# A change to a kernel

A Trainium2 kernel in Tile. Each change is traced through the code before it is run; then its result is given, and at the end why.

## The inputs

From the reference program:

~~~python
D_MODEL = 1024
BATCH = 1
SEQ = 512
DEPTH = 2
GRID_W = 64
CTX_LEN = 256
N_BRANCH = 4
BRANCH_W = 512
Q_BLOCK = 128
ROPE_THETA = 10000.0
NEG_INF = -1e30
LN_EPS = 1e-5
RMS_EPS = 1e-6
MLA_HEADS = 8
MLA_Q_RANK = 256
MLA_KV_RANK = 128
MLA_NOPE = 64
MLA_ROPE = 32
MLA_V = 64
MLA_SCALE = (MLA_NOPE + MLA_ROPE) ** -0.5
RWKV_HEADS = 8
RWKV_HEAD = 64
RWKV_W = RWKV_HEADS * RWKV_HEAD
RWKV_W_LORA = 64
RWKV_A_LORA = 64
RWKV_G_LORA = 128
RWKV_GN_EPS = 64e-5
GQA_HEADS = 8
GQA_KV_HEADS = 2
GQA_HEAD = 64
GQA_SCALE = GQA_HEAD ** -0.5
WIN_HEADS = 8
WIN_KV_HEADS = 2
WIN_HEAD = 64
WINDOW = 128
WIN_SCALE = WIN_HEAD ** -0.5
PEER_HEADS = 8
PEER_N_KEYS = 128
PEER_EXPERTS = PEER_N_KEYS * PEER_N_KEYS
PEER_TOPK = 16
PEER_DQ = 128
PEER_BLOCK = 128
DEEPNORM_ALPHA = (2 * DEPTH) ** 0.25
DEEPNORM_BETA = (8 * DEPTH) ** -0.25
MLA_IN = MLA_Q_RANK + MLA_KV_RANK + MLA_ROPE
RWKV_IN = 3 * RWKV_W + 2 * RWKV_W_LORA + 2 * RWKV_A_LORA + RWKV_G_LORA
GATE_IN = N_BRANCH * D_MODEL
~~~

The reference program's inputs, by name, type and shape:

~~~text
x: float32 [1, 512, 1024]
c: float32 [1, 1024]
ctx: float32 [1, 256, 1024]
c_ctx: float32 [1024]
ada_w: float32 [2, 1024, 6144]
ada_b: float32 [2, 6144]
w_in: float32 [2, 1024, 7968]
mla_q_norm: float32 [2, 256]
mla_kv_norm: float32 [2, 128]
mla_w_uq: float32 [2, 256, 768]
mla_w_ukv: float32 [2, 128, 1024]
rwkv_mu: float32 [2, 2, 1920]
rwkv_w0: float32 [2, 2, 512]
rwkv_w2: float32 [2, 2, 64, 512]
rwkv_a0: float32 [2, 2, 512]
rwkv_a2: float32 [2, 2, 64, 512]
rwkv_g2: float32 [2, 128, 512]
rwkv_k_k: float32 [2, 512]
rwkv_k_a: float32 [2, 512]
rwkv_r_k: float32 [2, 8, 64]
rwkv_ln_g: float32 [2, 512]
rwkv_ln_b: float32 [2, 512]
gqa_q_norm: float32 [2, 64]
gqa_k_norm: float32 [2, 64]
win_sink: float32 [2, 8]
w_branch: float32 [2, 4, 512, 1024]
w_out: float32 [2, 1024, 1024]
ln1_g: float32 [2, 1024]
ln1_b: float32 [2, 1024]
peer_wq: float32 [2, 1024, 1024]
peer_keys: float32 [2, 8, 2, 128, 64]
peer_u: float32 [2, 16384, 1024]
peer_v: float32 [2, 16384, 1024]
ln2_g: float32 [2, 1024]
ln2_b: float32 [2, 1024]
~~~

## The kernel

This version passes the check below. Parts that the changes do not touch are left out, as marked.

~~~python
import math
from contextlib import ExitStack
import concourse.bass as bass
import concourse.tile as tile
from concourse import mybir
from concourse._compat import with_exitstack
F32 = mybir.dt.float32
F32R = mybir.dt.float32r
BF = mybir.dt.bfloat16
U32 = mybir.dt.uint32
AF = mybir.ActivationFunctionType
OP = mybir.AluOpType
AX = mybir.AxisListType
PSUM = bass.MemoryType.PSUM
DRAM = bass.MemoryType.DRAM
P = 128
D = 1024
DC = 8
TL = 512
TC = 256
T = TL + TC
# ... lines 22 to 32 left out
NE = 128
GT = 32
GATHER = (1, 1)
LAG = 24
# ... lines 37 to 41 left out
C_ID, C_ONE, C_IND, C_GMF, C_GMB, C_WMP, C_WMN, C_IOTA, C_SMF = [i * 128 for i in range(9)]
# ... lines 43 to 52 left out
def tile_backbone(ctx: ExitStack, tc: tile.TileContext, I, out, taps=None, upto=99):
    nc = tc.nc
    sy, ac, ve, gp, pe = nc.sync, nc.scalar, nc.vector, nc.gpsimd, nc.tensor
    cnt = [0]
    def nm(s):
        cnt[0] += 1
        return f"{s}_{cnt[0]}"
# ... lines 60 to 64 left out
        if taps is not None and name in taps:
# ... lines 66 to 83 left out
    iota = cst[:, C_IOTA:C_IOTA + P]
# ... lines 85 to 115 left out
    gdr = dram.tile([24, P, NE, GT], F32, name="gdr")
    ascr = dram.tile([NE, P, T], F32, name="ascr")
# ... lines 118 to 124 left out
    def split(pool, src, shape, tag, bufs=None, heng=None, leng=None):
        kw = {} if bufs is None else {"bufs": bufs}
        H = pool.tile(shape, F32R, name=nm(tag + "H"), tag=tag + "H", **kw)
        L = pool.tile(shape, F32R, name=nm(tag + "L"), tag=tag + "L", **kw)
        splitH(heng or ac, H, src)
        (leng or ve).tensor_tensor(L, src, H.bitcast(F32), op=OP.subtract)
        return H, L
    def mm_acc(outs, lhs, rhs, nk):
        for k in range(nk):
            lH, lL = lhs(k)
            rH, rL = rhs(k)
            for a, (lw, rw) in enumerate(((lH, rH), (lH, rL), (lL, rH))):
                for o, lo, hi in outs:
                    pe.matmul(o, lw, rw[:, lo:hi], start=(k == 0 and a == 0), stop=(k == nk - 1 and a == 2))
    def c3(x):
        return x.rearrange("p (c t) -> p c t", t=CH)
    def tr(o, i, n=P):
        pe.transpose(o, i, ident[:n, :n])
    wp = ctx.enter_context(tp(name="wp", bufs=2))
    def view(t, shape):
        if len(shape) == 2:
            return t[:, :shape[1]]
        return t[:, :shape[1] * shape[2]].rearrange("p (a b) -> p a b", b=shape[2])
    def wraw(src, shape, ring=None, bufs=None):
        raw = view((ring or wp).tile([P, 1024], F32, name=nm("wr"), tag="wr", bufs=bufs), shape)
# ... lines 150 to 152 left out
    def wtile(src, shape, pool=None, ring=None):
        pool = pool or wp
        raw = wraw(src, shape, ring)
        H = view(pool.tile([P, 1024], F32R, name=nm("wH"), tag="wH"), shape)
        L = view(pool.tile([P, 1024], F32R, name=nm("wL"), tag="wL"), shape)
        with tc.high_priority():
            ac.copy(H, raw)
            lsplit[0] = ve.tensor_tensor(L, raw, H.bitcast(F32), op=OP.subtract)
        return H, L
    lsplit = [None]
    sc32 = cons.tile([P, DC, 32], F32, name="sc32")
    ve.memset(sc32, 0.0)
    def ada_round(l, r, ps, sb, ring=None):
# ... lines 166 to 176 left out
        pt = ps.tile([P, 512], F32, name="pl")
# ... lines 178 to 191 left out
        ps = es.enter_context(tp(name="adaps", bufs=2, space=PSUM))
# ... lines 193 to 200 left out
        sl, sc = ExitStack(), ExitStack()
        pl = sl.enter_context(tp(name=f"xlat{l}", bufs=1, side="right"))
        pc = sc.enter_context(tp(name=f"xctx{l}", bufs=1, side="right"))
        return sl, sc, [[p.tile([P, DC, n], F32R, name=nm("X")) for _ in range(2)] for p, n in ((pl, TL), (pc, TC))]
    xlat, xctx, X = xtiles(0)
    for l in range(DEPTH):
        last = l == DEPTH - 1
        TN = TL if last else T
        NB = TN // P
        src_x = I["xc"] if l == 0 else xscr
        (XLH, XLL), (XCH, XCL) = X
        with xlat:
            T3B = 12
            with xctx, ExitStack() as e1:
# ... lines 215 to 244 left out
                with ExitStack() as er:
# ... lines 246 to 259 left out
                    def feature(f, m):
                        W = wload(I["w_rwkv"][l, f], [P, DC, P])
                        pw = psw.tile([P, 1024], F32, name="pw")
# ... lines 263 to 277 left out
                        pw = psw.tile([P, 1024], F32, name="pw")
# ... lines 279 to 353 left out
                        pb = psw.tile([P, 1024], F32, name="pw")
# ... lines 355 to 360 left out
                        pv = psw.tile([P, 1024], F32, name="pw")
# ... lines 362 to 373 left out
                    for hp in range(4):
# ... lines 375 to 384 left out
                        late = [lambda v=v, hp=hp: values(hp, v), prepare(hp, r, k, v, kk, rt)]
# ... lines 386 to 424 left out
                def rope(dst, x, b, nh, hd):
# ... lines 426 to 432 left out
                    t4 = t2.rearrange("p h (i two) -> p h i two", two=2)
# ... lines 434 to 437 left out
                def latent(nat):
                    st = s1.tile([P, 6, 2], F32, name="mst")
# ... lines 440 to 464 left out
                def heads(br, nat):
                    ac.dma_start(vscr[br], nat[:, :, 640:768])
                    if br == 0:
                        st = s1.tile([P, 6, 10], F32, name="gst")
# ... lines 469 to 487 left out
                        pw = psw.tile([P, 1024], F32, name="pw")
# ... lines 489 to 497 left out
                def gate_chunk(f, lat, cx, pp, dst):
                    W = wload(I["w_gate"][l, f], [P, DC, P])
                    pw = pp.tile([P, 1024], F32, name="pw")
# ... lines 501 to 529 left out
            with ExitStack() as e2:
                rw = e2.enter_context(tp(name=f"rw{l}", bufs=1))
                psw = e2.enter_context(tp(name=f"s2w{l}", bufs=2, space=PSUM))
                psg = e2.enter_context(tp(name=f"s2g{l}", bufs=1, space=PSUM))
# ... lines 534 to 538 left out
                NDb = rw.tile([P, 32, 32], F32, name="ND")
# ... lines 540 to 548 left out
                class Halves:
# ... lines 550 to 555 left out
                    def load(self, rows, src, first):
                        t = self.t[(0 if first else 1) ^ self.d][rows]
                        if self.d:
                            sy.dma_start(t, src(6, 12) if first else src(0, 6))
                        elif first:
                            sy.dma_start(t[:, 0:4], src(8, 12))
                            sy.dma_start(t[:, 4:6], src(0, 2))
                        else:
                            sy.dma_start(t, src(2, 8))
# ... lines 565 to 576 left out
                def rwkv_pair(hp, loaded):
                    AR, BK, UV = loaded
                    PCs = [pcs[:, hp, d, :] for d in range(2)]
                    X = rw.tile([P, 32, 32], F32, name=nm("X"), tag="X", bufs=1)
# ... lines 581 to 583 left out
                    for d in range(2):
                        for q in (range(3), (2, 1, 0))[d]:
                            pg = psw.tile([P, 1024], F32, name="pw")
# ... lines 587 to 599 left out
                    W = rw.tile([P, 32, 32], F32, name=nm("W"), tag="W", bufs=1)
# ... lines 601 to 636 left out
                    pz = psw.tile([P, 1024], F32, name="pw")
# ... lines 638 to 646 left out
                    po = psw.tile([P, 1024], F32, name="pw")
# ... lines 648 to 659 left out
                    for s in range(NCH):
# ... lines 661 to 663 left out
                        pt = psg.tile([P, 512], F32, name="pg")
# ... lines 665 to 671 left out
                            p0s = psw.tile([P, 2, 512], F32, name="pw", tag="pw")
# ... lines 673 to 678 left out
                        pu = psc.tile([P, 512], F32, name="pc")
# ... lines 680 to 704 left out
                            py = psw.tile([P, 2, 512], F32, name="pw", tag="pw")
# ... lines 706 to 727 left out
                    nb = NB
# ... lines 729 to 742 left out
                    pt = psw.tile([P, 1024], F32, name="pw")
# ... lines 744 to 750 left out
                    pg2 = psw.tile([P, 1024], F32, name="pw")
# ... lines 752 to 756 left out
                def gate_lat(f):
                    H, L = wtile(I["w_gate"][l, f], [P, DC, P])
# ... lines 759 to 781 left out
        LH = [(0, TN // 2), (TN // 2, TN)]
        def dh(n):
            return [(0, 256), (256, n)] if n > 512 else [(0, n)]
        def mean_mm(pm, z, c, lo, hi):
            pe.matmul(pm[:, :hi - lo], ones, z[:, c, lo:hi], start=(c == 0), stop=(c == DC - 1))
        def fold(pool, go, bo, m, kshift, kscale):
            G2 = pool.tile([P, DC, 2], F32, name=nm("G2"), tag="G2")
            B2 = pool.tile([P, DC, 2], F32, name=nm("B2"), tag="B2")
            sc = m[:, kscale * 8:kscale * 8 + 8, :]
# ... lines 791 to 794 left out
        def layer_norm(pool, psv, pm, z, lo, hi, go, bo, dst, GB=None, dests=None, nat=None):
            n = hi - lo
            nb = n // P
# ... lines 798 to 808 left out
            st = pool.tile([P, 8], F32, name=nm("lnst"), tag="lnst", bufs=2)[:, :2 * nb]
# ... lines 810 to 816 left out
            for c in range(DC):
                zc = z[:, c, lo:hi]
                ve.tensor_tensor(zc, zc, pr[:, :n], op=OP.mult)
                if GB is not None:
                    h = lt("hx")
                    for a, b, s in segs(lo, hi):
                        H, L = dests(c, a, b, s)
# ... lines 824 to 828 left out
                    if nat is not None:
                        for b0, t in nat:
                            if lo <= b0 < hi:
                                pt = psv.tile([P, 512], F32, name="pv")
# ... lines 833 to 836 left out
        def gather(rows, tab, ix):
            gp.indirect_dma_start(out=rows, out_offset=None, in_=tab,
                                  in_offset=bass.IndirectOffsetOnAxis(ap=ix, axis=0))
        NY = GATHER[l]
        ND = NB - NY
        TD = ND * P
        NG = TD // GT
        with ExitStack() as ep:
            bigp = ep.enter_context(tp(name=f"big{l}", bufs=1))
            gat = ep.enter_context(tp(name=f"gat{l}", bufs=1))
            def big():
                return bigp.tile([P, DC * TN], F32, name=nm("big"), tag="big")
            gix = [gat.tile([P, P], U32, name=f"gix{y}") for y in range(NY)]
            gcw = [gat.tile([P, P], F32, name=f"gcw{y}") for y in range(NY)]
            hn = [gat.tile([P, D], F32, name=f"hn{y}") for y in range(NY)]
            acc = big().rearrange("p (c t) -> p c t", c=DC)
            with ExitStack() as e3:
# ... lines 854 to 860 left out
                def merge(i, first, Y, ps=None):
                    YH, YL = Y
                    for dp in range(DC // 2):
                        H, L = wtile(I["w_branch"][l, i, dp], [P, 8, P])
# ... lines 865 to 881 left out
                def attend(pool, q, kx, vx, scale, h, o, o0, ranges, masks, sink):
# ... lines 883 to 885 left out
                    S = psw.tile([P, 1024], F32, name="pw")
# ... lines 887 to 904 left out
                    pt = pool.tile([P, T], F32, name=nm("pt"), tag="pt", bufs=3)
# ... lines 906 to 920 left out
                def branch(bi, pool, qget, kget, vget, scale, window, sinks):
                    YH, YL = ytiles()
                    for hp in range(4):
                        for lo, hi, s in streams_l:
                            o = pso.tile([P, 512], F32, name="po")
                            for b in range(lo // P, hi // P):
                                for h in (2 * hp, 2 * hp + 1):
# ... lines 928 to 930 left out
                                    elif window:
# ... lines 932 to 934 left out
                                        if b > 0:
                                            masks.append((512 - nl, wmp))
                                        if b < 3:
                                            masks.append((512 - P, wmn))
                                    else:
                                        rg = [(0, 0, TL), (512, TL, TC)]
                                    attend(pool, qget(h, b), kget(h), vget(h), scale, h, o, b * P - lo, rg, masks,
                                           None if sinks is None else sinks[:, h:h + 1])
                            ac.copy(YH[:, hp, lo:hi], o[:, :hi - lo])
                            ve.tensor_tensor(YL[:, hp, lo:hi], o[:, :hi - lo], YH[:, hp, lo:hi].bitcast(F32),
                                             op=OP.subtract)
                    if taps is not None and f"y{bi}{l}" in taps:
                        tap(f"y{bi}{l}", YH.bitcast(F32))
                    return YH, YL
                yraw = yp.tile([P, 4, TN], F32, name=nm("yraw"), tag="YH")
                YB = ytiles()
                for hp in range(4):
                    ac.dma_start(yraw[:, hp, :], ybscr[:, hp, :TN])
                    ac.copy(YB[0][:, hp, :], yraw[:, hp, :])
                    ve.tensor_tensor(YB[1][:, hp, :], yraw[:, hp, :], YB[0][:, hp, :].bitcast(F32), op=OP.subtract)
                with ExitStack() as em:
                    ml = em.enter_context(tp(name=f"ml{l}", bufs=1))
                    qT = ml.tile([P, 8, TN], F32, name="qT")
                    kT = ml.tile([P, 8, T], F32, name="kT")
                    vm = ml.tile([P, 6, 512], F32, name="vm")
                    with ExitStack() as em2:
# ... lines 961 to 965 left out
                        sy.dma_start(dT, mlascr)
                        sy.dma_start(uq, I["w_uq"][l].rearrange("(c p) n -> p c n", p=P))
                        sy.dma_start(ukv, I["w_ukv"][l])
                        sy.dma_start(kr, krscr)
                        for b in range(6):
                            ts = slice(b * P, (b + 1) * P)
                            for nme in ("q", "k") if b < NB else ("k",):
                                pw = psw.tile([P, 1024], F32, name="pw")
                                x = m2.tile([P, 8, 96], F32, name=nm("xqk"), tag="xqk", bufs=2)
                                if nme == "q":
# ... lines 976 to 980 left out
                                    if b < 4:
                                        ac.copy(x[:, :, :64], p3[:, :, :64])
# ... lines 983 to 987 left out
                                        ve.tensor_tensor(t1, p3[:, :, 64:], cos.unsqueeze(1).to_broadcast([P, 8, 32]),
                                                         op=OP.mult)
                                        x4 = p3[:, :, 64:].rearrange("p h (i two) -> p h i two", two=2)
                                        t4 = t2.rearrange("p h (i two) -> p h i two", two=2)
                                        for j in range(2):
                                            ve.tensor_tensor(t4[:, :, :, j], x4[:, :, :, 1 - j],
                                                             sin[:, :, j].unsqueeze(1).to_broadcast([P, 8, 16]),
                                                             op=OP.mult)
                                        ve.tensor_tensor(x[:, :, 64:], t1, t2, op=OP.add)
                                    else:
                                        ac.copy(x, p3)
                                else:
# ... lines 1000 to 1002 left out
                                    ac.copy(x[:, :, :64], p3[:, :, :64])
                                    gp.tensor_copy(x[:, :, 64:], kr[:, b:b + 1, :].to_broadcast([P, 8, 32]))
                                    ve.tensor_copy(vm[:, b, :].rearrange("p (h d) -> p h d", d=64), p3[:, :, 64:])
                                dst = qT if nme == "q" else kT
                                for h0 in (0, 4):
                                    pt = pst.tile([P, 512], F32, name="ptp")
                                    for j in range(4):
                                        tr(pt[:96, j * P:(j + 1) * P], x[:, h0 + j, :])
                                    ac.copy(dst[:96, h0:h0 + 4, ts], pt[:96].rearrange("p (j t) -> p j t", t=P))
# ... lines 1012 to 1015 left out
                with ExitStack() as em:
                    at = em.enter_context(tp(name=f"at2{l}", bufs=1))
                    prev, pi = YA, 0
                    for br in range(2):
                        gq = em.enter_context(tp(name=f"gq{br}{l}", bufs=1))
                        qg = gq.tile([P, 4, TN], F32, name="qg")
                        kg = gq.tile([P, 2, T], F32, name="kg")
                        vg = gq.tile([P, 6, P], F32, name="vg")
                        sy.dma_start(qg, qscr[br][:, :, :TN])
                        sy.dma_start(kg, kscr[br])
                        sy.dma_start(vg, vscr[br])
# ... lines 1027 to 1038 left out
            ring = ep.enter_context(tp(name=f"ring{l}", bufs=4))
            with ExitStack() as eh:
                hp_ = eh.enter_context(tp(name=f"hp{l}", bufs=1, side="right"))
                HH = hp_.tile([P, DC, TN], F32R, name="HH")
                HL = hp_.tile([P, DC, TN], F32R, name="HL")
                with ExitStack() as e4:
# ... lines 1045 to 1049 left out
                    AH = o4.tile([P, DC, TN], F32R, name="AH")
                    AL = o4.tile([P, DC, TN], F32R, name="AL")
                    z = acc
                    for dc in range(DC):
                        ac.copy(AH[:, dc, :], acc[:, dc, :])
                        ve.tensor_tensor(AL[:, dc, :], acc[:, dc, :], AH[:, dc, :].bitcast(F32), op=OP.subtract)
                    gth = o4.tile([P, DC, 2], F32, name="gth")
                    ve.tensor_scalar(gth, mods[l][:, 16:24, :], 0.5 / ALPHA, None, op0=OP.mult)
                    GB = fold(o4, V_LN1G, V_LN1B, mods[l], 3, 4)
                    for lo, hi in LH:
                        pm = psm.tile([P, 512], F32, name="pm")
                        for dc in range(DC):
                            H, L = wtile(I["w_out"][l, dc], [P, DC, P])
                            xr = o4.tile([P, TN // 2], F32, name=nm("xr"), tag="xr", bufs=3)
                            ac.dma_start(xr, src_x[:, dc, lo:hi])
                            pw = psw.tile([P, 512], F32, name="pw")
                            mm_acc([(pw[:, :hi - lo], lo, hi)],
                                   lambda k: (H[:, k, :], L[:, k, :]), lambda k: (AH[:, k, :], AL[:, k, :]), DC)
                            for a, b, s in segs(lo, hi):
                                ve.scalar_tensor_tensor(z[:, dc, a:b], pw[:, a - lo:b - lo], gth[:, dc, s:s + 1],
                                                        xr[:, a - lo:b - lo], op0=OP.mult, op1=OP.add)
                            mean_mm(pm, z, dc, lo, hi)
                        layer_norm(o4, psv, pm, z, lo, hi, V_LN1G, V_LN1B, xmscr, GB,
                                   lambda c, a, b, s: (HH[:, c, a:b], HL[:, c, a:b]),
                                   [((ND + y) * P, hn[y]) for y in range(NY)])
                tap(f"xm{l}", xmscr[:, :, :TN])
                if upto < 6:
                    return
                with ExitStack() as e5:
                    t5 = e5.enter_context(tp(name=f"t5{l}", bufs=1))
                    u5 = e5.enter_context(tp(name=f"u5{l}", bufs=1))
                    x5 = e5.enter_context(tp(name=f"x5{l}", bufs=1))
                    psu = e5.enter_context(tp(name=f"t5u{l}", bufs=4, space=PSUM))
                    pss = e5.enter_context(tp(name=f"t5s{l}", bufs=2, space=PSUM))
                    psg = e5.enter_context(tp(name=f"t5g{l}", bufs=2, space=PSUM))
                    V16 = t5.tile([P, NB, 8, 2, 16], F32, name="V16")
# ... lines 1086 to 1119 stand in the diff
                        ve.tensor_tensor(cand[:, :, 16:72].rearrange("p h (a b) -> p h a b", b=8),
                                         v1[:, :, 1:8].unsqueeze(3).to_broadcast([P, 8, 7, 8]),
# ... lines 1122 to 1127 stand in the diff
                            x, v, ix = cand[:, h, :], best[:, h, :], pos[:, h, :]
                            x2 = t5.tile([P, P], F32, name=nm("sc2"), tag="sc2", bufs=3)
                            ve.max(v[:, 0:8], x)
                            ve.match_replace(x2[:, :80], v[:, 0:8], x, -3.0e38)
# ... lines 1132 to 1139 stand in the diff
                        ve.tensor_scalar(cu, pos, 7, None, op0=OP.bitwise_and)
                        rf, cf, t9, af, bf = st("rf"), st("cf"), st("t9"), st("af"), st("bf")
                        ve.tensor_copy(rf, ru)
# ... lines 1143 to 1231 stand in the diff
            if upto < 7:
                return
            acc = big().rearrange("p (c t) -> p c t", c=DC)
            stay = TD <= 384
            GV = 4
            an = ep.enter_context(tp(name=f"an{l}", bufs=1))
            gth = an.tile([P, DC, 2], F32, name="gth2")
            ve.tensor_scalar(gth, mods[l][:, 40:48, :], 1.0 / ALPHA, None, op0=OP.mult)
            def residual(c, lo, hi, src, pool, bufs=None):
                xr = pool.tile([P, 512], F32, name=nm("xr"), tag="xr", bufs=bufs)[:, :hi - lo]
                sy.dma_start(xr, xmscr[:, c, lo:hi])
                for a, b, s in segs(lo, hi):
                    ve.scalar_tensor_tensor(acc[:, c, a:b], src[:, a - lo:b - lo], gth[:, c, s:s + 1],
                                            xr[:, a - lo:b - lo], op0=OP.mult, op1=OP.add)
            accn = [an.tile([P, D], F32, name=f"accn{y}") for y in range(NY)]
            def norm_psum():
                return (ep.enter_context(tp(name=f"n7m{l}", bufs=2, space=PSUM)),
                        ep.enter_context(tp(name=f"n7v{l}", bufs=2, space=PSUM)))
            if not stay:
                psm, psn = norm_psum()
            with ExitStack() as e6:
                x6 = e6.enter_context(tp(name=f"x6{l}", bufs=1))
                x6v = e6.enter_context(tp(name=f"x6s{l}", bufs=2 if stay else 6))
                psv = e6.enter_context(tp(name=f"x6v{l}", bufs=1 if stay else 4, space=PSUM))
                vtab = I["peer_v"].rearrange("l i j d -> (l i j) d")
                feed = [(j, y) for j in range(NE) for y in range(-1, NY)]
                ready = []
                def fetch():
                    if not feed:
                        return
                    j, y = feed.pop(0)
                    raw = ring.tile([P, D], F32, name=nm("vr"), tag="wr")
                    if y < 0:
                        sy.dma_start(raw, I["peer_v"][l][:, j, :])
                    else:
                        gather(raw, vtab, gix[y][:, j:j + 1])
                    ready.append(raw)
                def vload(j):
                    pool = wp if j % (2 if stay else 4) == 0 else x6v
                    raw = ready.pop(0)
                    H = pool.tile([P, D], F32R, name=nm("wH"), tag="wH")
                    L = pool.tile([P, D], F32R, name=nm("wL"), tag="wL")
                    ac.copy(H, raw)
                    return raw, H, L
                def vrest(raw, H, L):
                    ve.tensor_tensor(L, raw, H.bitcast(F32), op=OP.subtract)
                    fetch()
                    return H, L
                def chosen(j):
                    for y in range(NY):
                        rows = ready.pop(0)
                        if j == 0:
                            ve.tensor_scalar(accn[y], rows, gcw[y][:, 0:1], None, op0=OP.mult)
                        else:
                            ve.scalar_tensor_tensor(accn[y], rows, gcw[y][:, j:j + 1], accn[y],
                                                    op0=OP.mult, op1=OP.add)
                        fetch()
                NGR = NE // GV
                GA, AT = {}, {}
                def loadg(g):
                    if g < NGR:
                        GA[g] = x6.tile([P, NG, GV, GT], F32, name=nm("Gt"), tag="Gt", bufs=2)
                        sy.dma_start(GA[g], gdr[0:NG, :, GV * g:GV * g + GV, :].rearrange("b p j t -> p b j t"))
                def loada(h):
                    if h < NE // 2:
                        AT[h] = x6.tile([P, 2, TD], F32, name=nm("at"), tag="at", bufs=3)
                        sy.dma_start(AT[h], ascr[2 * h:2 * h + 2, :, :TD].rearrange("j p t -> p j t"))
                CC, VV = {}, {}
                def aux(j):
                    g, jj = j // GV, j % GV
                    def a0():
                        if jj == 0:
                            CC[g] = [x6.tile([P, GV, TD], F32R, name=nm(n), tag=n, bufs=2) for n in ("CH", "CL")]
                        VV[j] = vload(j)
                        at = AT[j // 2][:, j % 2]
                        ve.tensor_tensor(at.rearrange("p (b t) -> p b t", t=GT),
                                         at.rearrange("p (b t) -> p b t", t=GT), GA[g][:, :, jj, :], op=OP.mult)
                        if jj == GV - 1:
                            loadg(g + 2)
                    def a1():
                        ac.copy(CC[g][0][:, jj], AT[j // 2][:, j % 2])
                        VV[j] = vrest(*VV[j])
                    def a2():
                        ve.tensor_tensor(CC[g][1][:, jj], AT[j // 2][:, j % 2], CC[g][0][:, jj].bitcast(F32), op=OP.subtract)
# ... lines 1316 to 1318 left out
                for _ in range(4):
# ... lines 1320 to 1326 left out
                with tc.manual_schedule(engines={mybir.EngineType.PE, mybir.EngineType.DVE,
                                                 mybir.EngineType.Activation}):
# ... lines 1329 to 1331 left out
                    if stay:
                        for j in range(NE):
                            nxt = aux(j + 1) if j < NE - 1 else []
                            H, L = VV.pop(j)
                            CH_, CL_ = CC[j // GV]
                            for dc in range(DC):
                                ds = slice(dc * P, (dc + 1) * P)
                                for i, (w, x) in enumerate(((H, CH_), (H, CL_), (L, CH_))):
                                    pe.matmul(pacc[dc][:, :TD], w[:, ds], x[:, j % GV, :], start=(j == 0 and i == 0),
                                              stop=(j == NE - 1 and i == 2))
                                if dc % 2 and nxt:
                                    nxt.pop(0)()
                    else:
                        for g in range(NGR):
                            nxt = [f for j in range(GV * (g + 1), min(NE, GV * (g + 2))) for f in aux(j)]
                            Vs = [VV.pop(GV * g + k) for k in range(GV)]
                            CH_, CL_ = CC[g]
                            for lo, hi in dh(TD):
                                for dc in range(DC):
                                    pv = psv.tile([P, 512], F32, name="pv")
                                    mm_acc([(pv[:, :hi - lo], lo, hi)],
                                           lambda k: (Vs[k][0][:, dc * P:(dc + 1) * P], Vs[k][1][:, dc * P:(dc + 1) * P]),
                                           lambda k: (CH_[:, k, :], CL_[:, k, :]), GV)
                                    if nxt:
                                        nxt.pop(0)()
# ... lines 1357 to 1361 left out
                if stay:
                    n7 = e6.enter_context(tp(name=f"xr{l}", bufs=4))
                    for c in range(DC):
                        residual(c, 0, TD, pacc[c], n7)
# ... lines 1366 to 1372 left out
            if not last:
                xlat, xctx, X = xtiles(l + 1)
                GB = fold(n7, V_LN2G, V_LN2B, mods[l + 1], 0, 1)
                def dests(c, a, b, s):
                    o = TL * s
                    return X[s][0][:, c, a - o:b - o], X[s][1][:, c, a - o:b - o]
            for lo, hi in ((0, TD), (TD, TN)) if stay else ((0, 256), (256, TN)):
                if hi == TN:
                    for y in range(NY):
                        b0 = (ND + y) * P
                        for c0 in (0, 4):
                            pt = psn.tile([P, 512], F32, name="pv")
                            for c in range(4):
                                tr(pt[:, c * P:(c + 1) * P], accn[y][:, (c0 + c) * P:(c0 + c + 1) * P])
# ... lines 1387 to 1394 left out
def host_layout(inputs):
    import numpy as np
    A = {k: np.asarray(v) for k, v in inputs.items()}
# ... lines 1398 to 1400 left out
    def lhs(w):
        L, K, M = w.shape
# ... lines 1403 to 1493 left out
~~~

## The check

Each version is built for the chip and then run in the instruction-level simulator with its race detector on. The run must end, and the outputs must be finite and agree with the reference within bounds. A version can fail by a data race, a semaphore race, a deadlock, NaN or inf, wrong values, a read of memory that it has not written, or a refusal by the build. The simulator fills memory that was never written with NaN and refuses most reads of bytes that still belong to an earlier tile. Tile gives a tile its slot at its first write; tiles of one tag take their slots in the order in which the code first writes them, while other ready work may be reordered; a deadlock over slots is found when the kernel is built.

## Change 1, to the kernel above

~~~diff
--- before.py
+++ after.py
@@ -1086,34 +1086,21 @@
                     I16 = t5.tile([P, NB, 8, 2, 16], U32, name="I16")
                     keys = t5.tile([P, 8, P], F32, name="keys")
                     sy.dma_start(keys, I["keysT"][l])
-                    for lo, hi in LH:
-                        nb = (hi - lo) // P
-                        for h in range(8):
-                            H, L = wtile(I["peer_wq"][l, h], [P, DC, P])
-                            q = t5.tile([P, TN // 2], F32, name=nm("pq"), tag="pq", bufs=2)
-                            pw = psu.tile([P, 512], F32, name="pu")
-                            mm_acc([(pw[:, :hi - lo], lo, hi)],
-                                   lambda k: (H[:, k, :], L[:, k, :]), lambda k: (HH[:, k, :], HL[:, k, :]), DC)
-                            ac.copy(q, pw[:, :hi - lo])
-                            sc = t5.tile([P, 2, TN // 2], F32, name=nm("sc"), tag="sc", bufs=2)
+                    clock = {"pe": 0.0, "ve": 0.0}
+                    work = []
+                    def topk(lo, h, sc):
+                        for j in range((LH[0][1]) // P):
                             for s in range(2):
-                                pz = pss.tile([P, 512], F32, name="ps")
-                                for j in range(nb):
-                                    pe.matmul(pz[:, j * P:(j + 1) * P],
-                                              q[s * 64:s * 64 + 64, j * P:(j + 1) * P],
-                                              keys[s * 64:s * 64 + 64, h, :], start=True, stop=True)
-                                ac.copy(sc[:, s, :], pz[:, :nb * P])
-                            for j in range(nb):
-                                for s in range(2):
-                                    x = sc[:, s, j * P:(j + 1) * P]
-                                    v, ix = V16[:, lo // P + j, h, s, :], I16[:, lo // P + j, h, s, :]
-                                    x2 = t5.tile([P, P], F32, name=nm("sc2"), tag="sc2", bufs=3)
-                                    ve.max(v[:, 0:8], x)
-                                    ve.match_replace(x2, v[:, 0:8], x, -3.0e38)
-                                    ve.max(v[:, 8:16], x2)
-                                    ve.max_index(ix[:, 0:8], v[:, 0:8], x)
-                                    ve.max_index(ix[:, 8:16], v[:, 8:16], x2)
-                    def select(b):
+                                x = sc[:, s, j * P:(j + 1) * P]
+                                v, ix = V16[:, lo // P + j, h, s, :], I16[:, lo // P + j, h, s, :]
+                                x2 = t5.tile([P, P], F32, name=nm("sc2"), tag="sc2", bufs=3)
+                                ve.max(v[:, 0:8], x)
+                                ve.match_replace(x2, v[:, 0:8], x, -3.0e38)
+                                ve.max(v[:, 8:16], x2)
+                                ve.max_index(ix[:, 0:8], v[:, 0:8], x)
+                                ve.max_index(ix[:, 8:16], v[:, 8:16], x2)
+                                yield 1.05
+                    def select(b, out):
                         v1, v2 = V16[:, b, :, 0, :], V16[:, b, :, 1, :]
                         cand = t5.tile([P, 8, 80], F32, name=nm("cand"), tag="cand", bufs=2)
                         ve.tensor_tensor(cand[:, :, 0:16], v2, v1[:, :, 0:1].to_broadcast([P, 8, 16]), op=OP.add)
@@ -1122,6 +1109,7 @@
                                          v2[:, :, 0:8].unsqueeze(2).to_broadcast([P, 8, 7, 8]), op=OP.add)
                         ve.tensor_tensor(cand[:, :, 72:80], v1[:, :, 8:16], v2[:, :, 0:1].to_broadcast([P, 8, 8]),
                                          op=OP.add)
+                        yield 0.9
                         best = t5.tile([P, 8, 16], F32, name=nm("best"), tag="best", bufs=2)
                         pos = t5.tile([P, 8, 16], U32, name=nm("pos"), tag="pos", bufs=2)
                         for h in range(8):
@@ -1132,8 +1120,12 @@
                             ve.max(v[:, 8:16], x2[:, :80])
                             ve.max_index(ix[:, 0:8], v[:, 0:8], x)
                             ve.max_index(ix[:, 8:16], v[:, 8:16], x2[:, :80])
+                            yield 0.8
                         def st(name):
                             return t5.tile([P, 8, 16], F32, name=nm(name), tag="st", bufs=8)
+                        w = st("w")
+                        ve.tensor_tensor(w, best, best[:, :, 0:1].to_broadcast([P, 8, 16]), op=OP.subtract)
+                        ac.activation(w, w, AF.Exp)
                         ru = t5.tile([P, 8, 16], U32, name=nm("ru"), tag="ru", bufs=2)
                         cu = t5.tile([P, 8, 16], U32, name=nm("cu"), tag="cu", bufs=2)
                         ve.tensor_scalar(ru, pos, 3, None, op0=OP.logical_shift_right)
@@ -1143,89 +1135,191 @@
                         ve.tensor_copy(cf, cu)
                         ve.scalar_tensor_tensor(t9, rf, 9.0, cf, op0=OP.is_equal, op1=OP.mult)
                         ve.tensor_scalar(af, rf, -1.0, 0.0, op0=OP.add, op1=OP.max)
+                        yield 1.6
                         ve.tensor_tensor(af, af, t9, op=OP.add)
                         ve.tensor_tensor(bf, cf, t9, op=OP.subtract)
                         ve.tensor_scalar(rf, rf, 1.0, 8.0, op0=OP.is_equal, op1=OP.mult)
                         ve.tensor_tensor(bf, bf, rf, op=OP.add)
                         i16 = t5.tile([P, 8, 2, 16], F32, name=nm("i16"), tag="i16", bufs=2)
                         ve.tensor_copy(i16, I16[:, b])
+                        zs = t5.tile([P, 8], F32, name=nm("zs"), tag="zs", bufs=2)
+                        ve.tensor_reduce(zs, w, axis=AX.X, op=OP.add)
+                        ve.reciprocal(zs, zs)
+                        ve.tensor_tensor(w, w, zs.unsqueeze(2).to_broadcast([P, 8, 16]), op=OP.mult)
+                        yield 1.6
                         sel = []
                         for s, pf in ((0, af), (1, bf)):
                             oh = t5.tile([P, 8, 16, 16], F32, name=nm("oh"), tag="oh", bufs=1)
                             ve.tensor_tensor(oh, pf.unsqueeze(3).to_broadcast([P, 8, 16, 16]),
                                              iota[:, :16].unsqueeze(1).unsqueeze(1).to_broadcast([P, 8, 16, 16]),
                                              op=OP.is_equal)
+                            yield 2.2
                             ve.tensor_tensor(oh, oh, i16[:, :, s, :].unsqueeze(2).to_broadcast([P, 8, 16, 16]),
                                              op=OP.mult)
+                            yield 2.2
                             o_ = st("sel")
                             ve.tensor_reduce(o_, oh, axis=AX.X, op=OP.add)
                             sel.append(o_)
-                        w = st("w")
-                        ve.tensor_tensor(w, best, best[:, :, 0:1].to_broadcast([P, 8, 16]), op=OP.subtract)
-                        ac.activation(w, w, AF.Exp)
-                        zs = t5.tile([P, 8], F32, name=nm("zs"), tag="zs", bufs=2)
-                        ve.tensor_reduce(zs, w, axis=AX.X, op=OP.add)
-                        ve.reciprocal(zs, zs)
-                        ve.tensor_tensor(w, w, zs.unsqueeze(2).to_broadcast([P, 8, 16]), op=OP.mult)
-                        return [x.rearrange("p h k -> p (h k)") for x in (sel[0], sel[1], w)]
-                    for y in range(NY):
-                        si, sj, w = select(ND + y)
-                        ve.scalar_tensor_tensor(si, si, 128.0, sj, op0=OP.mult, op1=OP.add)
-                        if l:
-                            ve.tensor_scalar(si, si, float(l * NE * NE), None, op0=OP.add)
-                        ve.tensor_copy(gix[y], si)
-                        ve.tensor_copy(gcw[y], w)
-                    for b in range(ND):
-                        sel = select(b)
-                        pt = pss.tile([P, 512], F32, name="ps")
-                        for j, x in enumerate(sel):
-                            tr(pt[:, j * P:(j + 1) * P], x)
-                        T3 = t5.tile([P, 3, P], F32, name=nm("T3"), tag="T3", bufs=2)
-                        ac.copy(T3, pt[:, :384].rearrange("p (j t) -> p j t", t=P))
-                        for hb in range(P // GT):
-                            Gs = big()[:, :NE * GT].rearrange("p (n t) -> p n t", t=GT)
-                            for t4 in range(0, GT, 4):
-                                t_ = hb * GT + t4
-                                pg = psg.tile([P, 4, P], F32, name="pg")
-                                A = t5.tile([P, 4, P], F32, name=nm("A"), tag="A", bufs=2)
-                                ve.tensor_tensor(A, iota.unsqueeze(1).to_broadcast([P, 4, P]),
-                                                 T3[:, 0, t_:t_ + 4].unsqueeze(2).to_broadcast([P, 4, P]),
-                                                 op=OP.is_equal)
-                                for j in range(4):
-                                    B = t5.tile([P, P], F32, name=nm("B"), tag="B", bufs=6)
-                                    ve.tensor_scalar(B, iota, T3[:, 1, t_ + j:t_ + j + 1], T3[:, 2, t_ + j:t_ + j + 1],
-                                                     op0=OP.is_equal, op1=OP.mult)
-                                    pe.matmul(pg[:, j, :], A[:, j, :], B, start=True, stop=True)
-                                ac.copy(Gs[:, :, t4:t4 + 4], pg.rearrange("p t j -> p j t"))
-                            ac.dma_start(gdr[b * (P // GT) + hb], Gs)
+                            yield 2.2
+                        out.extend(x.rearrange("p h k -> p (h k)") for x in (sel[0], sel[1], w))
+                    def route():
+                        for y in range(NY):
+                            o = []
+                            yield from select(ND + y, o)
+                            si, sj, w = o
+                            ve.scalar_tensor_tensor(si, si, 128.0, sj, op0=OP.mult, op1=OP.add)
+                            if l:
+                                ve.tensor_scalar(si, si, float(l * NE * NE), None, op0=OP.add)
+                            ve.tensor_copy(gix[y], si)
+                            ve.tensor_copy(gcw[y], w)
+                            todo.extend((k, y) for k in range(P))
+                            yield 0.8
+                        last_ = None
+                        for b in range(ND):
+                            o = []
+                            yield from select(b, o)
+                            pt = pss.tile([P, 512], F32, name="ps")
+                            for j, x in enumerate(o):
+                                tr(pt[:, j * P:(j + 1) * P], x)
+                            T3 = t5.tile([P, 3, P], F32, name=nm("T3"), tag="T3", bufs=2)
+                            ac.copy(T3, pt[:, :384].rearrange("p (j t) -> p j t", t=P))
+                            N0 = t5.tile([P, P], F32, name=nm("N0"), tag="N0", bufs=2)
+                            ac.mul(N0, T3[:, 0, :], -1.0)
+                            yield 0.0
+                            for hb in range(P // GT):
+                                for t4 in range(0, GT, 4):
+                                    t_ = hb * GT + t4
+                                    A = t5.tile([P, 4, P], F32, name=nm("A"), tag="A", bufs=2)
+                                    for j in range(4):
+                                        ac.activation(A[:, j, :], iota, AF.Square, bias=N0[:, t_ + j:t_ + j + 1])
+                                    ac.activation(A, A, AF.Relu, bias=1.0, scale=-1.0)
+                                    Bs = [t5.tile([P, P], F32, name=nm("B"), tag="B", bufs=8) for _ in range(4)]
+                                    for j in range(4):
+                                        ve.tensor_scalar(Bs[j], iota, T3[:, 1, t_ + j:t_ + j + 1],
+                                                         T3[:, 2, t_ + j:t_ + j + 1], op0=OP.is_equal, op1=OP.mult)
+                                    if last_ is not None:
+                                        place(*last_)
+                                    last_ = (b * (P // GT) + hb, t4, A, Bs)
+                                    yield 1.05
+                        place(*last_)
+                    Gs_ = [None]
+                    def place(i, t4, A, Bs):
+                        if t4 == 0:
+                            Gs_[0] = big()[:, :NE * GT].rearrange("p (n t) -> p n t", t=GT)
+                        Gs = Gs_[0]
+                        pg = psg.tile([P, 4, P], F32, name="pg")
+                        for j in range(4):
+                            pe.matmul(pg[:, j, :], A[:, j, :], Bs[j], start=True, stop=True)
+                        clock["pe"] += 0.46
+                        ac.copy(Gs[:, :, t4:t4 + 4], pg.rearrange("p t j -> p j t"))
+                        if t4 == GT - 4:
+                            ac.dma_start(gdr[i], Gs)
+                    def background():
+                        while work and clock["ve"] <= clock["pe"]:
+                            c = next(work[0], None)
+                            if c is None:
+                                work.pop(0)
+                            else:
+                                clock["ve"] += c
                     acts = [u5.tile([P, P], F32, name=f"acts{y}") for y in range(NY)]
                     utab = I["peer_u"].rearrange("l e d -> (l e) d")
-                    todo = [(k, y) for k in range(P) for y in range(NY)]
+                    todo = []
                     held = []
-                    def dots(n):
-                        for rows, k, y in held[:n]:
-                            with tc.high_priority(), tc.issue_after(lsplit[0].ins):
-                                ve.scalar_tensor_tensor(rows, rows, 1.0, hn[y], op0=OP.mult, op1=OP.mult,
-                                                        accum_out=acts[y][:, k:k + 1])
-                        del held[:n]
-                    for j in range(NE):
-                        H, L = wtile(I["uT"][l, j], [P, DC, P], x5 if j % 3 == 2 else wp, ring=ring)
-                        a = u5.tile([P, TD], F32, name=nm("ga"), tag="ga", bufs=3)
-                        for lo, hi in dh(TD):
-                            pu = psu.tile([P, 512], F32, name="pu")
-                            mm_acc([(pu[:, :hi - lo], lo, hi)],
-                                   lambda k: (H[:, k, :], L[:, k, :]), lambda k: (HH[:, k, :], HL[:, k, :]), DC)
-                            ac.activation(a[:, lo:hi], pu[:, :hi - lo], AF.Gelu)
-                        ac.dma_start(ascr[j][:, :TD], a)
-                        dots(len(held))
-                        n = len(todo) * 1.0 / max(1, NE - 1 - j)
-                        while j >= LAG and todo and len(held) < n:
+                    order = []
+                    nu = 0
+                    for i in range(16):
+                        if i >= 6:
+                            order.append(("u", nu))
+                            nu += 1
+                        order.append(("q", i))
+                    order += [("u", j) for j in range(nu, NE)]
+                    raws, HLs, span = {}, {}, [0]
+                    def load(n):
+                        if n < len(order):
+                            kind, i = order[n]
+                            raws[n] = view(ring.tile([P, 1024], F32, name=nm("wr"), tag="wr"), [P, DC, P])
+                            sy.dma_start(raws[n], I["peer_wq"][l, i % 8] if kind == "q" else I["uT"][l, i])
+                    def cut(n):
+                        if n < len(order):
+                            raw = raws.pop(n)
+                            pool = x5 if n % 3 == 2 else wp
+                            HLs[n] = [view(pool.tile([P, 1024], F32R, name=nm(t), tag=t), [P, DC, P]) for t in ("wH", "wL")]
+                            ac.copy(HLs[n][0], raw)
+                            ve.tensor_tensor(HLs[n][1], raw, HLs[n][0].bitcast(F32), op=OP.subtract)
+                            clock["ve"] += 1.15
+                    def rows_in(n):
+                        span[0] = span[0] or len(todo) and (len(order) - 2 - n) / len(todo)
+                        if todo and n >= len(order) - 2 - len(todo) * span[0]:
                             k, y = todo.pop(0)
                             rows = ring.tile([P, D], F32, name=nm("rows"), tag="wr")
-                            with tc.high_priority():
-                                gather(rows, utab, gix[y][:, k:k + 1])
+                            gather(rows, utab, gix[y][:, k:k + 1])
                             held.append((rows, k, y))
-                    dots(len(held))
+                    def dot():
+                        rows, k, y = held.pop(0)
+                        ve.scalar_tensor_tensor(rows, rows, 1.0, hn[y], op0=OP.mult, op1=OP.mult,
+                                                accum_out=acts[y][:, k:k + 1])
+                        clock["ve"] += 1.2
+                    def product(n, pw, lo, hi):
+                        H, L = HLs[n]
+                        for k in range(DC):
+                            for i, (w, x) in enumerate(((H, HH), (H, HL), (L, HH))):
+                                pe.matmul(pw[:, :hi - lo], w[:, k, :], x[:, k, lo:hi], start=(k == 0 and i == 0),
+                                          stop=(k == DC - 1 and i == 2))
+                            clock["pe"] += 3 * (hi - lo) / 2400.0
+                            if k % 2:
+                                background()
+                    def scores(i, q):
+                        lo, hi = LH[i // 8]
+                        nb = (hi - lo) // P
+                        while len(work) > 1:
+                            clock["ve"] += sum(work.pop(0))
+                        sc = t5.tile([P, 2, TN // 2], F32, name=nm("sc"), tag="sc", bufs=2)
+                        for s in range(2):
+                            pz = pss.tile([P, 512], F32, name="ps")
+                            for j in range(nb):
+                                pe.matmul(pz[:, j * P:(j + 1) * P], q[s * 64:s * 64 + 64, j * P:(j + 1) * P],
+                                          keys[s * 64:s * 64 + 64, i % 8, :], start=True, stop=True)
+                            ac.copy(sc[:, s, :], pz[:, :nb * P])
+                        clock["pe"] += 0.23 * nb
+                        work.append(topk(lo, i % 8, sc))
+                        if i == 15:
+                            work.append(route())
+                    with tc.manual_schedule(engines={mybir.EngineType.PE, mybir.EngineType.DVE,
+                                                     mybir.EngineType.Activation}):
+                        for n in range(3):
+                            load(n)
+                        for n in range(2):
+                            cut(n)
+                        late = None
+                        for n, (kind, i) in enumerate(order):
+                            load(n + 3)
+                            cut(n + 2)
+                            rows_in(n)
+                            if kind == "q":
+                                lo, hi = LH[i // 8]
+                                pw = psu.tile([P, 512], F32, name="pu")
+                                product(n, pw, lo, hi)
+                                q = t5.tile([P, TN // 2], F32, name=nm("pq"), tag="pq", bufs=2)
+                                ac.copy(q, pw[:, :hi - lo])
+                                if late:
+                                    scores(*late)
+                                late = (i, q)
+                            else:
+                                a = u5.tile([P, TD], F32, name=nm("ga"), tag="ga", bufs=3)
+                                for lo, hi in dh(TD):
+                                    pu = psu.tile([P, 512], F32, name="pu")
+                                    product(n, pu, lo, hi)
+                                    if late:
+                                        scores(*late)
+                                        late = None
+                                    ac.activation(a[:, lo:hi], pu[:, :hi - lo], AF.Gelu)
+                                ac.dma_start(ascr[i][:, :TD], a)
+                            del HLs[n]
+                            while len(held) > 1 or held and n == len(order) - 1:
+                                dot()
+                        for x in work:
+                            for _ in x:
+                                pass
                     for y in range(NY):
                         ac.activation(acts[y], acts[y], AF.Gelu)
                         ve.tensor_tensor(gcw[y], gcw[y], acts[y], op=OP.mult)
~~~

### Trace

1. The diff, in order.
- Hunk 1: the q-projection loop goes; `topk` becomes a generator over `V16`, `I16`, tag `sc2`; `select` gains `out`.
- Hunks 2 and 3: yields; `w = st("w")` and its Exp move ahead of `rf … bf` in tag `st` (bufs 8).
- Hunk 4: the softmax moves up. `route` wraps the selects and fills `todo`. `A` is built on ScalarE from the new `N0`. `B` goes from 6 to 8 bufs. `place` lags one step and takes `big()`. `load`, `cut`, `rows_in`, `dot`, `product` and `scores` use `ring` (tag `wr`, 4 slots), `wp`/`x5`, `psu`, `pss` and `psg` inside `manual_schedule`.

2. Shapes. Layer 0: TN=768, NB=6, ND=5, TD=640, halves of 384, nb=3. Layer 1: TN=512, NB=4, ND=3, TD=384, halves of 256, nb=2. In `topk`, `LH[0][1] // P` equals nb in both layers. `order` has 144 entries: q0..q5 at n=0..5, then u0, q6, up to q15 at n=25, and u10..u127 at n=26..143. PSUM pools stay at 4+2+2 banks.

3. Does the late `scores` see the right `q`? `scores(0)` runs at n=1, after q1 is copied into the second `pq` slot. q2 then takes q0's slot, whose matmul readers are already emitted. q5 is scored at n=6 and q15 at n=26, where `route` is appended. All sixteen are scored, and `route` comes last in `work`, so every `V16` entry is written before `select` reads it.

4. Can `sc` (bufs 2) wait on an unemitted reader? `while len(work) > 1` drains all but the newest generator. When sc(i) is written, only topk(i−1) can be pending, and it reads the other slot. `c is None` handles `yield 0.0` correctly.

5. Tag `st`: eight tiles per select (w, rf, cf, t9, af, bf, two sel) in eight slots. The next select's `w` needs one free slot. All readers of the previous select's tiles (`tr`, or the copies into `gix` and `gcw`) are emitted before it starts. No cycle arises here.

6. Weight halves. The pool is x5 when n%3==2, otherwise wp (2 slots). `cut(2)` at n=0 takes x5. `cut(3)` at n=1 takes tile 0's slot, and product 0 is already emitted. `cut(4)` at n=2 takes tile 1's slot, and `cut(5)` at n=3 takes x5 after product 2. Each wait points to earlier code.

7. Ring before gathers. At iteration n, raw(n+2) is live and `load(n+3)` adds one, then `cut(n+2)` frees raw(n+2). The prologue holds three. With one row per iteration, a held row and a new row are added. At `load(n+3)`, raw(n+2), one held row and the new raw make three. At `rows_in`, raw(n+3), the held row and the new row make three. Four slots cover this even when they are handed out round-robin: `load(n+3)` comes four allocations after raw(n+1), which was cut at n−1, and row(n) comes four after row(n−2), which was dotted at n−1.

8. How many rows are gathered? `rows_in(n)` uses `if`, not `while`, so it pops at most one row per iteration. `todo` receives 128 entries at the end of the first select inside `route`, which is at n≥26. Let n0 be the first `rows_in` call with `todo` filled, so n0≥27. The calls from n0 to 143 number 144−n0 ≤ 117, which is below 128.

9. The condition by hand, with n0=27: span = (142−27)/128 = 0.898. At n=27 the test is 27 ≥ 142−115, so a row pops, up to rounding. At n=28 it is 28 ≥ 142−127·0.898 = 27.9, which pops. At n=80, with 75 left, 80 ≥ 74.6 pops. At n=143 one more pops, k=116. At least 11 entries, k=117..127, remain. A later n0 leaves more. After the loop only `work` is drained, and nothing consumes `todo`. The old code used `while j >= LAG and todo and len(held) < n` with a rate that grew above one, and so emptied the list.

10. The only writer of `acts[y][:, k:k + 1]` is `accum_out` in `dot`. The tile `acts` has no memset. The columns of step 9 are never written, yet `ac.activation(acts[y], acts[y], AF.Gelu)` reads all 128 columns. This holds on every schedule and first happens in layer 0.

11. What do those bytes hold? `acts` comes from `u5`, opened at `e5`, after the stage 1 to 4 pools have been opened and closed. Those pools held large SBUF tiles such as `qT`, `kT`, `AH` and `AL`. The slot of `acts` very probably overlays bytes that an earlier tile wrote, and the simulator refuses such a read. If the bytes were fresh, they would hold the NaN fill. The addresses are not printed, so the reused case is the likely one but is not certain.

12. The new `A`. Square of (iota − index) is 0 on a match and at least 1 otherwise. Relu(1 − x) then gives 1 or 0. The Trainium skill, "ScalarE: Activation LUTs", puts square and relu at a 1 ULP budget, so a mismatch leaves at most a residue near 1e-7. `N0` is written in SBUF by `ac.mul` before it is used as a bias. How the builder handles the immediate `bias=1.0` is not printed.

13. The lag in `place`. `A` has 2 slots. A(k) is written, then `place` reads A(k−1), and A(k+1) reuses that slot afterwards. `B` holds 4+4 = 8 live tiles, which matches bufs 8. `T3` and `N0` of block b+1 take the second slot. The final `place(*last_)` runs in the drain, so all `gdr` blocks are stored.

14. `big()` has one slot, held by `acc`, whose last readers are in stage 4. Each `Gs` waits for the store of the one before it. That `ac.dma_start` is emitted one `place` call earlier and depends only on earlier copies. NE·GT = 4096 fits in DC·TN, which is 6144 in layer 0 and 4096 in layer 1.

15. PSUM. The groups in `product` set `start` only on their first matmul. `place` and the transposes of `route` interleave between those matmuls but write other pools' banks, so no `first_mm` clears an open group. The `ps` tag alternates over 2 slots, each copied out directly after it is filled.

16. SBUF growth: `N0` adds 1 KiB and `B` adds 1 KiB per partition, and `x5` keeps the same tags. The total cannot be formed from the printed lines.

17. Weighing. No slot cycle appears in steps 4 to 7, 13 and 14, so the build should succeed. The certain fault is the read of unwritten `acts` columns in step 10. The forecast is a refused read of another tile's bytes at the Gelu in layer 0, with NaN as the runner-up.

Verdict before the run: it reads memory that it has not written, or goes out of bounds (chance of passing: 2 in 100).

### Result

The version read memory that it had not written, or went out of bounds.

~~~text
RuntimeError: Attempt to read data for sbuf tensor acts0_15553 (id: 1932) accessed memory that's potentially conflicting with
  - hx_1859_15476 (line 799, id: 1925)
~~~

## Trying a fix

Steps 8 to 10 found it: acts0_15553 in the message is `acts[0]`, and the refused bytes, last held by hx_1859_15476, are its unwritten columns. Step 9's pace `1 / span[0]` exceeds one row per iteration, so `rows_in` has to pop as many rows as that pace demands.

~~~diff
--- before.py
+++ after.py
@@ -1250,5 +1250,5 @@
                     def rows_in(n):
                         span[0] = span[0] or len(todo) and (len(order) - 2 - n) / len(todo)
-                        if todo and n >= len(order) - 2 - len(todo) * span[0]:
+                        while todo and n >= len(order) - 2 - len(todo) * span[0]:
                             k, y = todo.pop(0)
                             rows = ring.tile([P, D], F32, name=nm("rows"), tag="wr")
~~~

At n=142 the condition holds for any remaining row, so `todo` empties and `dot` writes all 128 columns. The clocks put n0 near 31 and 40, so at most two rows enter per iteration. `raw(n+3)`, one held row and two new rows fill the four `wr` slots exactly; each wait, even round-robin, points to an earlier cut or dot. A value error or race hidden behind the first stop remains possible. Chance of passing: 87 in 100.

The patched version passed the check.

The run passed in the simulator, not on a chip, so every `acts` column read has a writer. The patch cures the fault and keeps the paced gathers; it gives up the cap of one row per call, and with it the spare `wr` slot. Gathering and dotting the rest of `todo` after the loop, before the Gelu, should also give every column a writer; that was not run. The n0 values near 31 and 40 are estimates from `clock`, which the run does not print.

## Why change 1 failed

A tile read whole needs a writer for every column, and here column k is written once per entry popped from `todo`. That comes from the code: `accum_out=acts[y][:, k:k + 1]`. The earlier kernel had the same Gelu line, protected by `while j >= LAG and todo and len(held) < n`, which emptied the list.

A chip would be harmed too (not run): leftover bytes pass through Gelu into `gcw`, and `chosen(j)` uses all 128 columns.

The trace in hindsight. Steps 8 to 10 decided it; 144 entries, 117 calls and columns 117..127 recount correctly.

Step 9 has one false detail: the old loop had "a rate that grew above one". It started at 128/103 = 1.24 at j=24, fell to 1 at j=49 (78/78), and emptied the list at j=126.

Step 13 misplaces the final `place(*last_)`: by the printed `clock` values, layer 0 finishes `route` inside `background()` well before n=143, so the drain is only the latest point for it, and every `gdr` block is stored either way.

Step 11 guessed at unprinted addresses; the message confirms reused bytes, owned by `hx`, which was not among its examples. Steps 12 (`bias=1.0`) and 16 (SBUF total) rested on unprinted matter; the build accepted both. The message does not name the layer; layer 0 in step 10 is likely.

To carry over. When a work list is drained by a paced pop inside another loop, count the calls left after the list is filled against its length, and check that every column of a tile read whole afterwards has a writer.
